# A change to a kernel

A Trainium2 kernel in raw Bass. Each change is traced through the code before it is run; then its result is given, and at the end why.

## The inputs

From the reference program:

~~~python
D_MODEL = 1024
BATCH = 1
SEQ = 1024
DEPTH = 2
DEC_BATCH = 8
DEC_SEQ = 16
PAST_LEN = 512
CHUNK = 64
EPS = 1e-6
N_AB = (DEPTH + 1) // 2
N_C = DEPTH // 2
DN_HEADS = 8
DN_DK = 64
DN_DV = 64
CONV_W = 4
DN_QKV = DN_HEADS * (2 * DN_DK + DN_DV)
GLA_HEADS = 8
GLA_DK = 32
GLA_DV = 64
GLA_RANK = 16
GLA_NORMALIZER = 16.0
AB_SIZES = (DN_HEADS * DN_DK, DN_HEADS * DN_DK, DN_HEADS * DN_DV,
            DN_HEADS, DN_HEADS, DN_HEADS * DN_DV,
            GLA_HEADS * GLA_DK, GLA_HEADS * GLA_DK, GLA_HEADS * GLA_DV,
            GLA_RANK, GLA_HEADS * GLA_DV)
AB_IN = sum(AB_SIZES)
AB_MIX = DN_HEADS * DN_DV + GLA_HEADS * GLA_DV
C_HEADS = 16
C_HD = 64
C_BAND_CHUNKS = 8
C_PAST = C_BAND_CHUNKS * CHUNK
C_BAND = C_PAST + CHUNK
MAX_REL = 128
D_FF = ((8 * D_MODEL // 3 + 255) // 256) * 256
kernel_name = 'hybrid_streaming_gdn_gla_chunkattn_step'
~~~

The reference program's inputs, by name, type and shape:

~~~text
x_prompt: float32 [1, 1024, 1024]
x_sample: float32 [8, 16, 1024]
state_dn_conv: float32 [1, 8, 3, 1536]
state_dn: float32 [1, 8, 8, 64, 64]
state_gla: float32 [1, 8, 8, 32, 64]
cache_c_k: float32 [1, 8, 512, 16, 64]
cache_c_v: float32 [1, 8, 512, 16, 64]
ab_norm: float32 [1, 1024]
ab_w_in: float32 [1, 1024, 3616]
dn_conv_w: float32 [1, 4, 1536]
dn_a_log: float32 [1, 8]
dn_dt_bias: float32 [1, 8]
dn_out_norm: float32 [1, 64]
gla_gk_w2: float32 [1, 16, 256]
gla_gk_b: float32 [1, 256]
gla_out_norm: float32 [1, 64]
ab_w_out: float32 [1, 1024, 1024]
c_norm: float32 [1, 1024]
c_w_qkv: float32 [1, 1024, 3072]
c_rel_bias: float32 [1, 16, 257]
c_w_out: float32 [1, 1024, 1024]
ffn_norm: float32 [2, 1024]
ffn_w_gu: float32 [2, 1024, 5632]
ffn_w_down: float32 [2, 2816, 1024]
final_norm: float32 [1024]
~~~

## The kernel

This version passes the check below. Parts that the changes do not touch are left out, as marked.

~~~python
from contextlib import ExitStack, contextmanager
import numpy as np
import concourse.bass as bass
from concourse import mybir
F32 = mybir.dt.float32
F32R = mybir.dt.float32r
U8 = mybir.dt.uint8
ALU = mybir.AluOpType
ACT = mybir.ActivationFunctionType
AX_X = mybir.AxisListType.X
ds = bass.ds
P = 128
D = 1024
KT = D // P
LP, BS, LS = 1024, 8, 16
T = LP + BS * LS
NT = T // P
NPT = LP // P
G, GN = 3, T // 3
# ... lines 20 to 75 left out
class Env:
    def __init__(self, nc, dram):
        self.nc, self.d = nc, dram
        self.top = ExitStack()
        self.scr = {}
        self.times = {}
# ... lines 82 to 85 left out
        before = self.nc.snapshot_sems()
# ... lines 87 to 103 left out
        return tuple(self.sb(ctx, f"{name}_{part}", [P, KT, T], F32R) for part in ("high", "low"))
    def keep_warm(self, count, bank=7):
        for _ in range(count):
            self.nc.tensor.matmul(self.PS[:, bank, :], self.ident, self.cf[:, 0:512], start=True, stop=True)
    def dram(self, name, shape, kind="Internal"):
        self.scr[name] = self.nc.dram_tensor(f"{name}_dram", shape, F32, kind=kind).ap()
        return self.scr[name]
class Part:
    def __init__(self, sync, gpsimd, tensor, scalar, vector, credits):
        self.sync, self.gpsimd, self.tensor, self.scalar, self.vector = sync, gpsimd, tensor, scalar, vector
        self.credits = credits
# ... lines 115 to 147 left out
def load_norm(e, hT, wraw, ws):
    nc, d, PS, xT, ident = e.nc, e.d, e.PS, e.xT, e.ident
# ... lines 150 to 158 left out
    TPG = GN // P
    SETS, ROOM = 3, 7
    row, rt = e.mix_row, e.mix_by_token
    with e.stage() as ctx:
# ... lines 163 to 169 left out
        x_in = [e.sem(ctx, f"x_in{t}") for t in range(NT)]
        w_in = [e.sem(ctx, f"w_conv_in{s}") for s in range(2)]
        (consts, rec_in, gains_in, gains_turned, gains_kept, masks_kept, eps_set, squared, rooted, inverted, spread, row_kept,
         turned, kept_first, kept_second, x_gained, high, low, saved, w_high, w_low) = e.sem(
# ... lines 174 to 187 left out
        def _(sp):
            def load(t):
                sp.dma_start(tok[:, t % ROOM], xp[tile(t)] if t < NPT else xs).then_inc(x_in[t], 16)
            def save(a, b):
# ... lines 192 to 194 left out
                sp.dma_start(saved_x[:, :, c], xT[:, :, c]).then_inc(saved, 16)
# ... lines 196 to 213 left out
        def _(pe):
# ... lines 215 to 226 left out
            for t in range(NT):
                pe.wait_ge(x_in[t], 16)
# ... lines 229 to 243 left out
        def _(act):
            def square(t):
                act.wait_ge(x_in[t], 16)
# ... lines 247 to 249 left out
                if t % TPG == TPG - 1:
# ... lines 251 to 253 left out
                    nc.scalar.activation(rt[:, c], ss[:, c], ACT.Sqrt, scale=1.0 / D, bias=eps[:, 0:1]).then_inc(rooted, 1)
            def keep_row(j):
                act.wait_ge(spread, j + 1)
                nc.scalar.copy(row[:, j * GN:(j + 1) * GN], row_bank(j)).then_inc(row_kept, 1)
            square(0)
            square(1)
            for t in range(NT):
                act.wait_ge(turned, 2 * t + 1)
                nc.scalar.copy(xT[:, 0:4, tile(t)], half(t, 0)).then_inc(kept_first, 1)
# ... lines 263 to 265 left out
                nc.scalar.copy(hi[:, :, tile(t)], gained[:, t % 2]).then_inc(high, 1)
# ... lines 267 to 270 left out
        def _(dve):
            def low_part(t):
                dve.wait_ge(high, t + 1)
                nc.vector.tensor_tensor(lo[:, :, tile(t)], gained[:, t % 2], hi[:, :, tile(t)], ALU.subtract).then_inc(low, 1)
# ... lines 275 to 278 left out
            for t in range(NT):
                dve.wait_ge(turned, 2 * t + 2)
                nc.vector.tensor_copy(xT[:, 4:8, tile(t)], half(t, 1)).then_inc(kept_second, 1)
                if t >= 2:
                    dve.wait_ge(low, t - 1)
# ... lines 284 to 297 left out
        def _(pool):
            pool.wait_ge(x_in[TPG], 16)
            for s in range(2):
                pool.dma_start(wraw[:, s], wv[:, :, s * P:(s + 1) * P]).then_inc(w_in[s], 16)
            for s in range(2):
# ... lines 303 to 305 left out
                nc.gpsimd.tensor_tensor(ws[:, s, 1], wraw[:, s], ws[:, s, 0], ALU.subtract).then_inc(w_low, 1)
def product_split(nc, PS, banks, w, src, kts, between=None):
# ... lines 308 to 317 left out
def split_tile(e, pool, i, s, raw, ws, w_in, mm, high, split, ahead=0):
# ... lines 319 to 322 left out
    e.nc.gpsimd.tensor_copy(ws[:, s, 0], raw[:, s]).then_inc(high, 1)
    pool.wait_ge(high, n + 1)
# ... lines 325 to 330 left out
class Normed:
    def __init__(self, e, ctx, gain, hT):
        at = list(e.gain_of).index(gain) * KT
        self.e, self.nc, self.PS, self.xT = e, e.nc, e.PS, e.xT
        self.gain, self.hT = e.gains[:, at:at + KT], hT
        self.row, self.by_token = e.norm_row, e.norm_by_token
        self.eps = e.sb(ctx, "norm_eps", [P, 1])
        (self.eps_set, self.summed, self.rooted, self.inverted, self.spread, self.kept, self.high, self.low) = e.sem(
            ctx, "norm_eps_set", "norm_summed", "norm_rooted", "norm_inverted", "norm_spread", "norm_row_kept", "hT_high",
            "hT_low")
    def bank(self, j):
        return self.PS[:, 7 - j % 2, 0:GN]
    def sums(self, pe):
        for t in range(NT):
            m = self.nc.tensor.matmul(self.PS[:, 6, t:t + 1], self.row[:, t * P:(t + 1) * P], self.e.ones[:, 0:1],
                                      start=True, stop=True)
        m.then_inc(self.summed, 1)
# ... lines 348 to 356 left out
    def high_part(self, act, k):
        self.nc.scalar.activation(self.hT[0][:, k], self.xT[:, k], ACT.Copy, scale=self.gain[:, k:k + 1]).then_inc(self.high, 1)
    def high_piece(self, act, j, k):
        c = slice(j * GN, (j + 1) * GN)
        self.nc.scalar.activation(self.hT[0][:, k, c], self.xT[:, k, c], ACT.Copy, scale=self.gain[:, k:k + 1]).then_inc(self.high, 1)
    def root(self, act):
        act.wait_ge(self.eps_set, 1)
        act.wait_ge(self.summed, 1)
        self.nc.scalar.activation(self.by_token[:], self.PS[:, 6, 0:NT], ACT.Sqrt, scale=1.0 / D, bias=self.eps[:, 0:1]
                                  ).then_inc(self.rooted, 1)
    def keep_group(self, act, j):
        act.wait_ge(self.spread, j + 1)
        self.nc.scalar.copy(self.row[:, j * GN:(j + 1) * GN], self.bank(j)).then_inc(self.kept, 1)
    def set_eps(self, dve):
        self.nc.vector.memset(self.eps[:], EPS).then_inc(self.eps_set, 1)
    def low_part(self, dve, k):
        dve.wait_ge(self.high, k + 1)
        self.nc.vector.scalar_tensor_tensor(out=self.hT[1][:, k], in0=self.xT[:, k], scalar=self.gain[:, k:k + 1],
                                            in1=self.hT[0][:, k], op0=ALU.mult, op1=ALU.subtract).then_inc(self.low, 1)
    def low_piece(self, dve, j, k):
        c = slice(j * GN, (j + 1) * GN)
        dve.wait_ge(self.high, j * KT + k + 1)
        self.nc.vector.scalar_tensor_tensor(out=self.hT[1][:, k, c], in0=self.xT[:, k, c], scalar=self.gain[:, k:k + 1],
                                            in1=self.hT[0][:, k, c], op0=ALU.mult, op1=ALU.subtract).then_inc(self.low, 1)
# ... lines 381 to 383 left out
def ffn(e, ctx, w_gu, w_down, hT, norm, raw, w, room, wd, act_t, seam=None, follow=None):
    nc, d, PS, xT, ident = e.nc, e.d, e.PS, e.xT, e.ident
    wv = w_gu.rearrange("(k p) n -> p k n", p=P)
    final = follow is None
    TPG = GN // P
    ahead = int(seam is not None)
# ... lines 390 to 412 left out
    def group(j):
        return slice(j * GN, (j + 1) * GN)
# ... lines 415 to 446 left out
    def gpsimd(pool):
# ... lines 448 to 465 left out
        def split_next(n):
# ... lines 467 to 470 left out
            p.tensor_tensor(w[:, n, 1], raw[:, n], w[:, n, 0], ALU.subtract).then_inc(follow.w_low, 1)
# ... lines 472 to 476 left out
        def add_square_piece(j, n):
# ... lines 478 to 480 left out
            p.tensor_tensor(row[:, group(j)], row[:, group(j)], part[:, n % 2], ALU.add).then_inc(sq_added, 1)
# ... lines 482 to 499 left out
    def tensor(pe):
        def gate_up(i, f, first=False):
            for s, banks in enumerate((A, B)):
# ... lines 503 to 509 left out
                def weights(k):
                    if first and s == 0:
                        pe.wait_ge(norm.low, k + 1)
# ... lines 513 to 517 left out
        def first_gate():
            pe.wait_ge(gu_split, 1)
            for j in range(G):
                seam.wait_group(pe, j)
                for k in range(KT):
                    pe.wait_ge(norm.low, j * KT + k + 1)
# ... lines 524 to 608 left out
    def scalar(act):
# ... lines 610 to 625 left out
        def square(n):
# ... lines 627 to 631 left out
            nc.scalar.activation(row[:] if n == 0 else squares[n % 2], xT[:, n], ACT.Square).then_inc(x_squared, 1)
        def square_piece(j, n):
# ... lines 634 to 637 left out
            nc.scalar.activation(part[:, n % 2] if n else row[:, group(j)], x, ACT.Square).then_inc(x_squared, 1)
# ... lines 639 to 672 left out
    def vector(dve):
# ... lines 674 to 682 left out
        def activation(i, f, between=None):
            dve.wait_ge(gu_mm, i * 4 + f * 2 + 3)
            dve.wait_ge(act_lo, i * 2 + f + 1)
            nc.vector.tensor_tensor(groups(sg), groups(row[:]), PS[:, A:A + G, 0:GN], ALU.mult).then_inc(gate_scaled, 1)
# ... lines 687 to 690 left out
            nc.vector.tensor_tensor(groups(sg), groups(sg), PS[:, B:B + G, 0:GN], ALU.mult).then_inc(multiplied, 1)
# ... lines 692 to 695 left out
        def add_piece(j, n):
            dve.wait_ge(down_mm, DOWN0 + j * KT + n + 1)
            x = xT[:, n, group(j)]
            nc.vector.tensor_tensor(x, x, PS[:, (j * KT + n) % BANKS, 0:GN], ALU.add).then_inc(x_added, 1)
# ... lines 700 to 763 left out
class Follow:
    def __init__(self, norm, view, w_high, w_low, load):
        self.norm, self.view, self.w_high, self.w_low, self.load = norm, view, w_high, w_low, load
        self.wait_bank = self.wait_squares = self.wait_room = None
class Seam:
    def __init__(self, gu_split, hi_done, wait_group, wait_squares, wait_last):
        self.gu_split, self.hi_done = gu_split, hi_done
        self.wait_group, self.wait_squares, self.wait_last = wait_group, wait_squares, wait_last
def project_add(e, ctx, w, src, pair, ws, raw, sq, next_view, next_raw, norm):
    nc, PS, xT, row = e.nc, e.PS, e.xT, e.norm_row
    wv = w.rearrange("(k p) n -> p k n", p=P)
    hi, lo = pair
    in0, in1, high, split, src_high, src_low, mm, mm_part, added, squared, sq_added, gu_split, hi_done = e.sem(
# ... lines 777 to 802 left out
    def tensor(pe):
        def multiply(i, s, first=False):
            pe.wait_ge(split, i * 2 + s + 1)
            pe.wait_ge(added, i * 2 + s + 1)
# ... lines 807 to 811 left out
        def multiply_last():
            pe.wait_ge(split, KT)
            pe.wait_ge(added, KT)
# ... lines 815 to 833 left out
    def scalar(act):
# ... lines 835 to 837 left out
        for n in range(LAST):
            act.wait_ge(added, n + 3)
            if n > 2:
                act.wait_ge(sq_added, n - 2)
            nc.scalar.activation(sq[:, n % 2] if n else row[:], xT[:, n], ACT.Square).then_inc(squared, 1)
        act.wait_ge(sq_added, KT - 3)
        for j in range(G):
# ... lines 845 to 847 left out
            act.wait_ge(added, KT + 2 + j)
            c = slice(j * GN, (j + 1) * GN)
            nc.scalar.activation(sq[:, 1, c], xT[:, LAST, c], ACT.Square).then_inc(squared, 1)
            for k in range(3, KT):
                norm.high_piece(act, j, k)
    def vector(dve):
# ... lines 854 to 862 left out
        for n in range(LAST):
            dve.wait_ge(mm, n + 3)
            b = 3 * (n % 2)
            nc.vector.tensor_tensor(groups(xT[:, n]), groups(xT[:, n]), PS[:, b:b + G, 0:GN], ALU.add).then_inc(added, 1)
# ... lines 867 to 869 left out
        for j in range(G):
            wait_product(dve, j)
            x = xT[:, LAST, j * GN:(j + 1) * GN]
            nc.vector.tensor_tensor(x, x, PS[:, 3 + j, 0:GN], ALU.add).then_inc(added, 1)
# ... lines 874 to 886 left out
    def dve_credits(dve):
        dve.sem_inc(added, 2)
    def wait_group(pe, j):
        pe.wait_ge(added, KT + 1)
    def wait_squares(pe):
        pe.wait_ge(sq_added, KT - 2 + G)
    def wait_last(pe):
        pe.wait_ge(added, KT + 1 + G)
# ... lines 895 to 897 left out
def conv_projection(e, ctx, hT, wraw, ws, rest_raw):
    nc, d, PS, ident = e.nc, e.d, e.PS, e.ident
# ... lines 900 to 915 left out
    (state_in, state_turned, state_kept, w0, w1, mm, raw_ready, state_put, conv_step, conv_done, gathered, silu_done,
     turned, tok_ready, squared, ss_done, stored0, stored1, rows_out, new_turned, new_kept, pad, w_high, w_low) = e.sem(
# ... lines 918 to 940 left out
    def gpsimd(pool):
        pool.sem_inc(squared, 2)
        pool.sem_inc(w_high, 2)
        pool.sem_inc(w_low, 2)
        def square(i, s):
# ... lines 946 to 960 left out
        def split(i, s, more=True):
            split_tile(e, pool, i, s, wraw, ws, w_in, mm, w_high, w_low, 1)
            if more:
                pool.wait_ge(w_low, i * 2 + s + 1)
# ... lines 965 to 984 left out
    def tensor(pe):
# ... lines 986 to 1004 left out
        def multiply(i, s, between=None):
            pe.wait_ge(w_low, i * 2 + s + 1)
# ... lines 1007 to 1059 left out
    def vector(dve):
# ... lines 1061 to 1066 left out
        def keep_raw(i, s):
# ... lines 1068 to 1072 left out
            nc.vector.tensor_tensor(raws[:, s, :, o:], PS[:, b + 2, LP - 2 * GN:GN].rearrange("p (b l) -> p b l", b=BS),
                                    row[:, LP:T].rearrange("p (b l) -> p b l", b=BS), ALU.mult).then_inc(raw_ready, 1)
# ... lines 1075 to 1102 left out
        def sums(i, s):
            n = i * 2 + s
            dve.wait_ge(squared, n + 3)
            nc.vector.reduce_sum(e.ss[:, :, ds(n * 2, 2)], sq[:, s].rearrange("p (t h c) -> p t h c", t=NT, h=2),
                                 AX_X).then_inc(ss_done, 1)
# ... lines 1108 to 1138 left out
    done = ConvDone(weights_read, weights_in, misc_read, sums_done, turned_kept, misc_ready, rows_stored)
    return Part(sync, gpsimd, tensor, scalar, vector,
                dict(gpsimd=nothing, tensor=nothing, scalar=nothing, vector=nothing)), done
class ConvDone:
    def __init__(self, weights_read, weights_in, misc_read, sums_done, turned_kept, misc_ready, rows_stored):
        self.weights_read, self.weights_in, self.misc_read, self.sums_done = weights_read, weights_in, misc_read, sums_done
        self.turned_kept, self.misc_ready, self.rows_stored = turned_kept, misc_ready, rows_stored
def rest_projection(e, ctx, hT, raw, out, ws_first, base, done):
    nc, d, PS, ident, misc = e.nc, e.d, e.PS, e.ident, e.misc
# ... lines 1148 to 1164 left out
    w_high, w_low, mm, copied = e.sem(ctx, "w_high", "w_low", "rest_mm", "rest_copied")
# ... lines 1166 to 1185 left out
    def gpsimd(pool):
        def load(b, h):
            k = slice(h * KH, (h + 1) * KH)
            pool.dma_start(raw[:, h], wv[:, k, COLS[b]:COLS[b] + 512]).then_inc(w_in[h], 16)
        for b in range(4):
            for q in range(4):
# ... lines 1192 to 1196 left out
                if b == 0 and q == 0:
                    done.weights_in(pool)
                    done.weights_read(pool)
                if b == 0 and q == 2:
                    done.misc_read(pool)
                    done.sums_done(pool)
                if b == 1 and q == 0:
                    done.turned_kept(pool)
                    done.rows_stored(pool)
# ... lines 1206 to 1208 left out
                nc.gpsimd.tensor_tensor(piece(b, 1, q), src, piece(b, 0, q), ALU.subtract).then_inc(w_low, 1)
                if b < 3 and q % 2:
                    pool.wait_ge(w_low, n + 1)
                    load(b + 1, h)
    def sync(sp):
        done.sums_done(sp)
        done.rows_stored(sp)
# ... lines 1216 to 1224 left out
    def tensor(pe):
        def row_tile(b, t, k):
            n = b * NT + t
            c = slice(t * P, (t + 1) * P)
# ... lines 1229 to 1233 left out
        def token_products():
            done.misc_ready(pe)
# ... lines 1236 to 1245 left out
        done.turned_kept(pe)
        for q in range(4):
            pe.wait_ge(w_low, q + 1)
# ... lines 1249 to 1252 left out
        for b in range(4):
            for t in range(3 if b == 0 else 0, NT):
                pe.wait_ge(copied, b * NT + t - 2)
                for k in range(KT):
                    if t == 0 and k % 2 == 0:
                        pe.wait_ge(w_low, b * 4 + k // 2 + 1)
# ... lines 1259 to 1295 left out
    def vector(dve):
        done.sums_done(dve)
        nc.vector.memset(eps[:], EPS).then_inc(eps_set, 1)
        done.rows_stored(dve)
# ... lines 1300 to 1330 left out
class Tally:
    def __init__(self, sem, per):
        self.sem, self.per = sem, per
    def wait(self, eng, k, n=None):
        if k >= 0:
            eng.wait_ge(self.sem, k * self.per + (self.per if n is None else n))
def recurrences(e, ctx, at_, ahead):
    nc, d, PS, ident, c = e.nc, e.d, e.PS, e.ident, e.const
    qkv, rest = e.scr["qkv"], e.scr["rest"]
# ... lines 1340 to 1400 left out
    S = sb("dn_state", [P, H // 2, 2, DK])
# ... lines 1402 to 1452 left out
    def blocks(b0, rows=slice(0, P), w=Q):
        return PS[rows, b0, 0:H * w].rearrange("p (h t) -> p h t", h=H)
    def quad(b):
        return slice(Q * b, Q * b + Q)
    def of_parity(ap, x):
        return ap.rearrange("p m (q y l) -> p m q y l", y=2, l=LS)[:, :, :, x]
    def dn_rows(h):
        return slice(DK * (h % 2), DK * (h % 2) + DK), h // 2
    def gla_rows(h):
        return slice(GK * (h % 4), GK * (h % 4) + GK), h // 4
# ... lines 1463 to 1473 left out
    def each(turn):
        for n in range(-1, NT + 1):
            turn(n if 0 <= n < NT else None, n + 1 if n + 1 < NT else None, n - 1 if n >= 1 else None)
    def sync(sp):
        def load(k):
            t = order[k]
            r = slice(t * P, (t + 1) * P)
# ... lines 1481 to 1508 left out
        def store_keys(x):
            i, b = divmod(x, BS // 2)
            sp.wait_ge(keys_kept, x + 1)
            sp.dma_start(e.scr["kT"][i][:, 2 * b:2 * b + 2], keys(x).rearrange("p (b r) -> p b r", b=2)
                         ).then_inc(keys_out[x % 3], 16)
        def store_rows(s):
            o_ready.wait(sp, s)
            go_kept.wait(sp, s)
            sp.dma_start(e.scr["o"][order[s] * P:(order[s] + 1) * P], ob[:, s % 2]).then_inc(o_out[s % 2], 16)
        def turn(i, n, s):
            if i == NT - 1:
# ... lines 1520 to 1524 left out
                ahead.load_rows(sp, 0)
                ahead.load_rows(sp, 1)
                ahead.load_gains(sp)
                for x in units(i):
                    store_keys(x)
                    if x + 3 < NU:
                        load_keys(x + 3)
                    if x == units(i)[3]:
# ... lines 1533 to 1542 stand in the diff
                load(n + 1)
            c_ = i if i is not None else -1
            for x in units(c_):
                store_keys(x)
            if s != NT - 1:
                for x in units(c_ + 1)[:3]:
                    load_keys(x)
# ... lines 1550 to 1552 left out
                         .rearrange("b p v -> p b v")).then_inc(states_in, 16)
        for m in range(2):
            sp.dma_start(GSs[:, m], d["state_gla"][0].rearrange("b h k v -> b (h k) v")[:, m * P:(m + 1) * P]
                         .rearrange("b p v -> p b v")).then_inc(states_in, 16)
        each(turn)
        s_added.wait(sp, NT - 1)
        gs_added.wait(sp, NT - 1)
# ... lines 1560 to 1565 stand in the diff
    def gpsimd(pool):
        tt_ = nc.gpsimd.tensor_tensor
        def spread(k):
            upto = c("upto_s" if sample(k) else "upto_p")
            g = col(e.gdn, k)
            dec_sum.wait(pool, k - 1)
# ... lines 1572 to 1626 left out
        def turn(i, n, s):
# ... lines 1628 to 1635 left out
        each(turn)
    def tensor(pe):
# ... lines 1638 to 1673 left out
        def gram(k, moving, done):
# ... lines 1675 to 1677 left out
            x.then_inc(done.sem, 1)
# ... lines 1679 to 1734 left out
        def z_half(k):
            t64_ready.wait(pe, k)
            l32_put.wait(pe, k)
            for h in range(H):
                x = mm(blocks(0, slice(64, P), 64)[:, h], bt[0:64, k % 2, h, 64:P], tt64[:, h], start=True, stop=True)
            x.then_inc(z64_mm.sem, 1)
        def du_half(k):
            z64_kept.wait(pe, k)
            diag_put.wait(pe, k)
            for h in range(H):
                x = mm(blocks(0, slice(0, 64), 64)[:, h], z64[64:P, h], u[64:P, k % 2, h, 64:P], start=True, stop=True)
            x.then_inc(du64_mm.sem, 1)
        def pairs(k, r):
# ... lines 1748 to 1758 left out
            for x, j in enumerate(jobs):
                for m in range(2):
                    for h in range(4):
                        rows = slice(GK * h, GK * h + GK)
# ... lines 1763 to 1779 left out
        def sample_reads(src, states, nrows, bank, first=False):
            tiles_ = P // nrows
            for x in range(2):
                for m in range(H // tiles_):
                    for b in range(B):
                        for r in range(tiles_):
                            rows = slice(nrows * r, nrows * r + nrows)
                            y = mm(PS[quad(b), bank + r, m * DK:(m + 1) * DK], src[rows, x, m, quad(b)],
                                   states[rows, m, 2 * b + x], start=(first and x == 0 and m == 0), stop=(x == 1),
# ... lines 1789 to 1929 left out
        def turn(i, n, s):
# ... lines 1931 to 2003 left out
    def scalar(act):
# ... lines 2005 to 2016 left out
        def keep_z_half(k):
            z64_mm.wait(act, k)
            du64_mm.wait(act, k - 1)
            copy(z64[64:P], blocks(0, slice(64, P), 64)).then_inc(z64_kept.sem, 1)
# ... lines 2021 to 2112 left out
        def last_turn(i, s):
# ... lines 2114 to 2117 left out
            ahead.square(act, 0)
# ... lines 2119 to 2121 left out
            ahead.root(act, 0)
# ... lines 2123 to 2125 left out
            ahead.square(act, 1)
# ... lines 2127 to 2129 left out
            ahead.root(act, 1)
# ... lines 2131 to 2134 left out
            ahead.high(act, 0)
            ahead.square(act, 2)
            ahead.root(act, 2)
            keep_w(i)
            ahead.high(act, 1)
        def turn(i, n, s):
# ... lines 2141 to 2153 left out
            if s == NT - 1:
                ahead.weight(act, 0)
                ahead.high(act, 2)
# ... lines 2157 to 2181 left out
        each(turn)
    def vector(dve):
# ... lines 2184 to 2219 left out
        def merge64(k):
            du64_mm.wait(dve, k)
            v.tensor_copy(u[0:64, k % 2, :, 64:P], blocks(0, slice(0, 64), 64)).then_inc(u_done.sem, 1)
# ... lines 2223 to 2304 left out
        def add_state(k):
            s_mm.wait(dve, k)
            sd_ready.wait(dve, k)
            for h in range(2):
                r = slice(h * DK, (h + 1) * DK)
                x = tt_(S[r, :, h], Sd[r, :, h], PS[r, 6, :].rearrange("p (m h v) -> p m h v", m=4, h=2)[:, :, h], ALU.add)
            x.then_inc(s_added.sem, 1)
        def add_gla_state(k):
            gst_mm.wait(dve, k)
            gsd_ready.wait(dve, k)
            for h in range(4):
                r = slice(h * GK, (h + 1) * GK)
# ... lines 2317 to 2339 left out
        def last_turn(i, s):
# ... lines 2341 to 2345 left out
            ahead.sums(dve, 0)
            put_level(i, 3)
            output(s)
            ahead.gate(dve, 0)
            put_level(i, 4)
            ahead.sums(dve, 1)
# ... lines 2352 to 2354 left out
            ahead.gate(dve, 1)
            place(i, 1)
            merge64(i)
            ahead.low(dve, 0)
            place(i, 2)
            ahead.sums(dve, 2)
            place(i, 3)
            ahead.gate(dve, 2)
        def turn(i, n, s):
# ... lines 2364 to 2369 left out
            if s == NT - 1:
                ahead.low(dve, 1)
# ... lines 2372 to 2378 left out
            if s is not None:
# ... lines 2380 to 2382 left out
                if s == NT - 1:
                    ahead.low(dve, 2)
# ... lines 2385 to 2405 left out
        each(turn)
# ... lines 2407 to 2411 left out
    def read(eng):
        gst_mm.wait(eng, NT - 1)
    def banks_read(eng):
        for x in (go_kept, o_ready, s_added, gs_added):
            x.wait(eng, NT - 1)
# ... lines 2417 to 2420 left out
        for s in range(3):
            eng.wait_ge(keys_out[s], 16 * len(range(s, NU, 3)))
    ahead.done = Done(rows_stored, read, banks_read, stored)
    return Part(sync, gpsimd, tensor, scalar, vector,
                dict(gpsimd=nothing, tensor=nothing, scalar=nothing, vector=nothing))
class Done:
# ... lines 2427 to 2434 stand in the diff
def mixer_out(e, ctx, hT, at_):
    nc, d, PS, ident, xT = e.nc, e.d, e.PS, e.ident, e.xT
    NH, WIDTH, TPG = 2 * H, 2 * H * DK, GN // P
    hi, lo = [x[:].rearrange("p k t -> p (k t)").rearrange("p (g k t) -> p g k t", g=G, k=KT) for x in hT]
    wv = d["ab_w_out"][0].rearrange("(k p) n -> p k n", p=P)
    w_hi = [e.at("w_mix_high", [P, KT, P], at_["w_mix"][2 * n], F32R) for n in range(KT)]
    w_lo = [e.at("w_mix_low", [P, KT, P], at_["w_mix"][2 * n + 1], F32R) for n in range(KT)]
    rows = e.at("mix_rows", [P, 2, WIDTH], at_["mix_rows"])
    gate = e.at("gate_rows", [P, 2, WIDTH], at_["gate_rows"])
    sq = e.at("o_sq", [P, WIDTH], at_["o_sq"])
    part = e.at("x_sq", [P, 2, GN], at_["x_sq"])
    gain = e.at("head_gains", [P, 2], at_["head_gains"])
    ss = e.at("o_ss", [P, 2, NH], at_["o_ss"])
    eps = e.at("o_eps", [P, 1], at_["o_eps"])
    o_in, gate_in = e.sem(ctx, "o_in0", "o_in1"), e.sem(ctx, "gate_in0", "gate_in1")
    w_in = [e.sem(ctx, f"w_in{n}") for n in range(KT)]
    x_in = [e.sem(ctx, f"x_in{n}") for n in range(KT)]
    (gain_in, eps_set, squared, summed, rooted, inverted, normed, gated, turned, high, low, w_high, w_low,
     mm, added, x_squared, sq_added) = e.sem(
# ... lines 2454 to 2460 stand in the diff
        return slice(j * GN, (j + 1) * GN)
    def tiles(j):
        return range(j * TPG, (j + 1) * TPG)
    def turned_bank(t, h):
        return PS[:, 1 + h if t < TPG else 4 + t % 2 * 2 + h, :].rearrange("p (k t) -> p k t", k=4)
    def oT_half(part_, t, h):
# ... lines 2467 to 2473 stand in the diff
            sp.wait_ge(turned, 2 * (t - 1))
        sp.dma_start(rows[:, t % 2], e.scr["o"][t * P:(t + 1) * P]).then_inc(o_in[t % 2], 16)
        if t >= 2:
            sp.wait_ge(gated, t - 1)
        sp.dma_start(gate[:, t % 2], e.scr["rest"][t * P:(t + 1) * P, 0:2].rearrange("t g c -> t (g c)")
                     ).then_inc(gate_in[t % 2], 16)
    def load_gains(sp):
# ... lines 2481 to 2489 stand in the diff
            ahead.done.banks_read(pe)
        for h in range(2):
            if 0 < t < TPG:
                pe.wait_ge(low, (t - 1) * 2 + h + 1)
            elif t >= TPG + 2:
                pe.wait_ge(low, (t - 2) * 2 + h + 1)
# ... lines 2496 to 2498 left out
    def weight(act, n):
        act.wait_ge(w_in[n], 16)
        if n >= 6:
            ahead.done.read(act)
        nc.scalar.copy(w_hi[n][:], w_raw[:, n]).then_inc(w_high, 1)
    def square_o(act, t):
        act.wait_ge(o_in[t % 2], 16 * (t // 2 + 1))
        if t:
            act.wait_ge(summed, t)
        nc.scalar.activation(sq[:], rows[:, t % 2], ACT.Square).then_inc(squared, 1)
    def root(act, t):
        act.wait_ge(eps_set, 1)
        act.wait_ge(summed, t + 1)
        nc.scalar.activation(ss[:, t % 2], ss[:, t % 2], ACT.Sqrt, scale=1.0 / DK, bias=eps[:, 0:1]).then_inc(rooted, 1)
    def high_part(act, t):
        if t == 0:
            act.wait_ge(gain_in, 16 * 4)
        if t == TPG:
            ahead.done.read(act)
            ahead.done.banks_read(act)
            ahead.done.stored(act)
        for h in range(2):
            act.wait_ge(turned, 2 * t + h + 1)
            nc.scalar.activation(oT_half(hi, t, h), turned_bank(t, h), ACT.Copy, scale=gain[:, h:h + 1]).then_inc(high, 1)
    def sums(dve, t):
        if t == 0:
            nc.vector.memset(eps[:], EPS).then_inc(eps_set, 1)
        dve.wait_ge(squared, t + 1)
        nc.vector.reduce_sum(ss[:, t % 2], heads(sq[:]), AX_X).then_inc(summed, 1)
    def norm_gate(dve, t):
        s = t % 2
        dve.wait_ge(rooted, t + 1)
        nc.vector.reciprocal(ss[:, s], ss[:, s]).then_inc(inverted, 1)
        dve.wait_ge(inverted, t + 1)
        o = heads(rows[:, s])
        nc.vector.tensor_tensor(o, o, bc(ss[:, s].rearrange("p (h o) -> p h o", o=1), (P, NH, DK)), ALU.mult
                                ).then_inc(normed, 1)
        dve.wait_ge(normed, t + 1)
        dve.wait_ge(gate_in[s], 16 * (t // 2 + 1))
        nc.vector.tensor_tensor(rows[:, s], rows[:, s], gate[:, s], ALU.mult).then_inc(gated, 1)
    def low_part(dve, t):
        for h in range(2):
            if t == 0:
                dve.wait_ge(gain_in, 16 * 4)
# ... lines 2543 to 2556 stand in the diff
        for n in range(KT):
            pool.wait_ge(w_high, n + 1)
            nc.gpsimd.tensor_tensor(w_lo[n][:], w_raw[:, n], w_hi[n][:], ALU.subtract).then_inc(w_low, 1)
    def tensor(pe):
        def product(j, n):
            if j == 0:
# ... lines 2563 to 2570 stand in the diff
                                         (lo if p == 1 else hi)[:, j, k], start=(k == 0 and p == 0),
                                         stop=(k == KT - 1 and p == 2))
            m.then_inc(mm, 1)
        for j in range(G):
            for n in range(KT):
# ... lines 2576 to 2582 stand in the diff
            if n == 0:
                out = e.norm_row[:, group(j)]
            else:
                if j or n >= 3:
                    act.wait_ge(sq_added, j * (KT - 1) + max(n - 2, 0))
                out = part[:, n % 2]
# ... lines 2589 to 2597 stand in the diff
                if j + 1 < G and n in (2, 4, 6):
                    high_part(act, tiles(j + 1)[n // 2 - 1])
    def vector(dve):
# ... lines 2601 to 2608 stand in the diff
            dve.wait_ge(x_squared, j * KT + n + 1)
            if n > 1:
# ... lines 2611 to 2627 stand in the diff
                        low_part(dve, t)
        add_square(G - 1, KT - 1)
    def nothing(eng):
        return None
    return Part(sync, gpsimd, tensor, scalar, vector,
                dict(gpsimd=nothing, tensor=nothing, scalar=nothing, vector=nothing)), ahead
def middle_places(x, row, high, low, rest, consts, decays):
# ... lines 2635 to 2644 left out
    stack(high, ("upto_g", 4096), ("decay", 4096), ("gla_states", 4096),
          ("k_decayed", 4096), ("v_beta", 4096), ("minus_wT", 2048), ("gla_q_exp", 3072), ("gla_k_decayed", 3072),
          ("dn_state", 2048), ("gla_state", 2048), ("states_decayed", 4096))
    stack(low, ("tile_qkv", 6144), ("tile_gla_qk", 2048), ("gla_k_exp", 1024), ("q_normed", 3072),
# ... lines 2649 to 2660 left out
def qkv_projection(e, ctx, hT, norm, wraw, ws, wv_first, cols):
    nc, d, PS, ident = e.nc, e.d, e.PS, e.ident
    wv = d["c_w_qkv"][0].rearrange("(k p) n -> p k n", p=P)
    qk, vr = e.scr["qk"], e.scr["v"]
# ... lines 2665 to 2669 left out
    w_high, w_low, w0, w1, mm, kept, turned, kcopied, st0, st1, kst0, kst1 = e.sem(
        ctx, "w_high", "w_low", "wqk_in0", "wqk_in1", "qk_mm", "qk_kept", "k_turned", "k_copied", "qk_stored0", "qk_stored1",
# ... lines 2672 to 2676 left out
    def load_v(pool, n):
        pool.dma_start(vraw[:, n % 2], wv[:, 2 * n:2 * n + 2, 2 * D:2 * D + 512]).then_inc(v_in[n], 16)
    def load(pool):
        for s in range(2):
            pool.wait_ge(w_low, s + 1)
# ... lines 2682 to 2684 left out
    follow = Follow(norm, wv, w_high, w_low, load)
    def gpsimd(pool):
        def split_v(n):
            k = slice(2 * n, 2 * n + 2)
# ... lines 2689 to 2695 left out
        with pool.Fori(1, NB // 2 - 1) as i:
            for s in range(2):
                split_tile(e, pool, i, s, wraw, ws, w_in, mm, w_high, w_low, 1)
                pool.wait_ge(w_low, i * 2 + s + 1)
# ... lines 2700 to 2702 left out
        for s in range(2):
            split_v(2 * s)
            split_v(2 * s + 1)
            split_tile(e, pool, NB // 2 - 1, s, wraw, ws, w_in, mm, w_high, w_low, 1)
# ... lines 2707 to 2723 left out
    def tensor(pe):
        def multiply(i, s, first=False, between=None):
            pe.wait_ge(w_low, i * 2 + s + 1)
            pe.wait_ge(kept, i * 2 + s + 1)
            def weights(k):
                if first:
                    pe.wait_ge(norm.low, k + 1)
                return ws[:, s, 0, k], ws[:, s, 1, k]
            product_split(nc, PS, 3 * s, weights, parts(hT), range(KT), between).then_inc(mm, 1)
        def turn(i, s):
# ... lines 2734 to 2740 left out
        def sums():
            follow.wait_squares(pe)
            norm.sums(pe)
# ... lines 2744 to 2747 left out
        multiply(0, 0, True, {6: sums})
# ... lines 2749 to 2754 left out
        with pe.Fori(0, NB // 4 - 1) as i:
            multiply(i + NB // 4, 1)
            turn(i, 0)
            multiply(i + NB // 4 + 1, 0)
            turn(i, 1)
        multiply(NB // 2 - 1, 1)
        turn(NB // 4 - 1, 0)
        turn(NB // 4 - 1, 1)
        pe.wait_ge(kcopied, 2 * (NB // 2) + 4)
        e.keep_warm(2)
    def scalar(act):
        norm.root(act)
# ... lines 2767 to 2775 left out
    def vector(dve):
# ... lines 2777 to 2779 left out
        with dve.Fori(0, NB // 4) as i:
            for s in range(2):
                dve.wait_ge(mm, i * 2 + s + 3)
                dve.wait_ge(stored[s], (i + 1) * 16)
                nc.vector.scalar_tensor_tensor(out=groups(cols[:, s]), in0=PS[:, 3 * s:3 * s + G, 0:GN],
                                               scalar=float(HD) ** -0.5, in1=r, op0=ALU.mult, op1=ALU.mult
                                               ).then_inc(kept, 1)
        with dve.Fori(0, NB // 4) as i:
            for s in range(2):
# ... lines 2789 to 2791 left out
                nc.vector.tensor_tensor(groups(cols[:, s]), r, PS[:, 3 * s:3 * s + G, 0:GN], ALU.mult
# ... lines 2793 to 2808 left out
def v_projection(e, hT, w_first, raw, w_tiles):
    nc, d, PS = e.nc, e.d, e.PS
# ... lines 2811 to 2813 left out
    with e.stage() as ctx:
# ... lines 2815 to 2820 left out
        in0, in1, w_high, w_low, mm, copied, s0, s1 = e.sem(
            ctx, "wv_in0", "wv_in1", "w_high", "w_low", "v_mm", "v_copied", "v_out0", "v_out1")
# ... lines 2823 to 2830 left out
        def _(pool):
            def load(n):
                pool.dma_start(raws[:, n % 2], wv[:, 2 * n:2 * n + 2, 2 * D + 512:3 * D]).then_inc(w_in[n % 2], 16)
            load(0)
            load(1)
            for n in range(KQ):
                k = slice(n % 2 * 2, n % 2 * 2 + 2)
# ... lines 2838 to 2841 left out
                nc.gpsimd.tensor_tensor(to[:, 1, k], raws[:, n % 2], to[:, 0, k], ALU.subtract).then_inc(w_low, 1)
                if n + 2 < KQ:
                    pool.wait_ge(w_low, n + 1)
# ... lines 2845 to 2850 left out
        def _(sp):
            sp.dma_start(ext[:, 127:RL], d["bias_falling"][0]).then_inc(b_in, 16)
            sp.wait_ge(b_ext, 1)
            sp.dma_start(e.scr["bias"], ext[:]).then_inc(b_out, 16)
            sp.wait_ge(b_out, 16)
            windows = bass.AP(e.scr["bias"].tensor, 127, [[RL, CH], [-1, P], [1, 2 * P]])
            sp.dma_start(e.scr["near"], windows).then_inc(windows_out, 16)
            for n, (j, t) in enumerate(order):
                c = slice(j * 512, (j + 1) * 512)
                sp.wait_ge(copied, n + 1)
                sp.dma_start(e.scr["v"][t * P:(t + 1) * P, c], out[:, n % 2]).then_inc(stored[n % 2], 16)
# ... lines 2862 to 2868 left out
        def _(pe):
            for n, (j, t) in enumerate(order):
                if n >= 4:
                    pe.wait_ge(copied, n - 3)
                for k in range(KT):
                    if j and t == 0 and k % 2 == 0:
                        pe.wait_ge(w_low, k // 2 + 1)
                    c = slice(t * P, (t + 1) * P)
# ... lines 2877 to 2890 left out
def attention(e, oT):
    nc, d, PS, ident, c = e.nc, e.d, e.PS, e.ident, e.const
# ... lines 2893 to 2924 left out
    with e.stage() as ctx:
        qh = e.sb(ctx, "q_pair", [P, 2, T])
        kh = e.sb(ctx, "k_pair", [P, 2, T])
# ... lines 2928 to 2959 left out
        def _(sp):
            for i in range(NPAIR):
# ... lines 2962 to 2964 left out
                sp.dma_start(qh[:, s], e.scr["qk"][i]).then_inc(qk_in[s], 16)
                sp.dma_start(kh[:, s], e.scr["qk"][i + NPAIR]).then_inc(qk_in[s], 16)
                for hp in range(2):
                    sp.dma_start(bias[:, s, hp, 3 * P:5 * P], e.scr["near"][i * 2 + hp]).then_inc(near_in[s], 16)
                sp.dma_start(vh[:, s], e.scr["v"].rearrange("(t p) c -> p t c", p=P)[:, :, i * P:(i + 1) * P]
                             ).then_inc(v_in[s], 16)
                sp.dma_start(kct[:, s], e.scr["kT"][i]).then_inc(kct_in[s], 16)
# ... lines 2972 to 2976 left out
                for hp in range(2):
                    for b in range(4):
                        r = 2 * LS * b + LS * hp
                        sp.dma_start(near[r:r + LS, s], e.scr["near"][i * 2 + hp][0:LS, 0:NS]).then_inc(rows_in[s], 16)
        @block.tensor
        def _(pe):
# ... lines 2983 to 3021 left out
            def turn(g):
# ... lines 3023 to 3236 left out
def build_program(nc, d, where, widths):
    e = Env(nc, d)
    with e.top as top:
# ... lines 3240 to 3243 left out
        e.PS = top.enter_context(nc.psum_tensor("PS", [P, 8, 512], F32))
# ... lines 3245 to 3264 left out
        with ExitStack() as ctx:
# ... lines 3266 to 3273 left out
                e.xT = e.sb(first, "xT", [P, KT, T])
# ... lines 3275 to 3279 left out
            with e.stage() as both:
                conv, done = conv_projection(e, both, hT, wraw, ws, rest_raw)
                together(e, both, conv, rest_projection(e, both, hT, rest_raw, rows, ws_half, base, done))
        spot = e.place()
        e.xT = e.sb(top, "xT", [P, KT, T])
# ... lines 3285 to 3288 left out
        with ExitStack() as ctx:
            high = e.place()
# ... lines 3291 to 3348 left out
~~~

## The check

Each version is built for the chip and then run in the instruction-level simulator with its race detector on. The run must end, and the outputs must be finite and agree with the reference within bounds. A version can fail by a data race, a semaphore race, a deadlock, NaN or inf, wrong values, a read of memory that it has not written, or a refusal by the build. The simulator fills memory that was never written with NaN and refuses most reads of bytes that still belong to an earlier tile.

## Change 1, to the kernel above

~~~diff
--- before.py
+++ after.py
@@ -1533,10 +1533,16 @@
                         store_rows(s)
                 ahead.load_rows(sp, 2)
                 wt_mm.wait(sp, i)
-                ahead.load_weights(sp)
+                ahead.load_weights(sp, 0, 4)
+                ahead.load_rows(sp, 3)
+                ahead.load_weights(sp, 4, 6)
+                ahead.load_x(sp, 0, 0)
+                ahead.load_weights(sp, 6, KT)
                 return
             if s is not None:
                 store_rows(s)
+            if s == NT - 1:
+                ahead.load_x(sp, 1, 0)
             if s == 1:
                 sample_states_out()
             if n is not None and n + 1 < NT:
@@ -1560,6 +1566,7 @@
         for h in range(2):
             r = slice(h * DK, (h + 1) * DK)
             sp.dma_start(d["dn_p"][0, 0].rearrange("(m h) k v -> h k m v", h=2)[h], S[r, :, h]).then_inc(states_out, 16)
+        ahead.load_x(sp, 2, 0)
         for h in range(4):
             r = slice(h * GK, (h + 1) * GK)
             sp.dma_start(d["gla_p"][0, 0].rearrange("(m h) k v -> h k m v", h=4)[h], GS[r, :, h]).then_inc(states_out, 16)
@@ -2427,8 +2434,8 @@
     def __init__(self, rows_stored, read, banks_read, stored):
         self.rows_stored, self.read, self.banks_read, self.stored = rows_stored, read, banks_read, stored
 class Ahead:
-    def __init__(self, load_rows, load_gains, load_weights, turn, square, root, high, weight, sums, gate, low):
-        self.load_rows, self.load_gains, self.load_weights = load_rows, load_gains, load_weights
+    def __init__(self, load_rows, load_gains, load_weights, load_x, turn, square, root, high, weight, sums, gate, low):
+        self.load_rows, self.load_gains, self.load_weights, self.load_x = load_rows, load_gains, load_weights, load_x
         self.turn, self.square, self.root, self.high, self.weight = turn, square, root, high, weight
         self.sums, self.gate, self.low = sums, gate, low
         self.done = None
@@ -2454,7 +2461,7 @@
         ctx, "head_gain_in", "o_eps_set", "o_squared", "o_summed", "o_rooted", "o_inverted", "o_normed",
         "o_gated", "o_turned", "oT_high", "oT_low", "w_high", "w_low", "out_mm", "out_added", "x_squared",
         "x_sq_added")
-    w_raw = xT[:].rearrange("p k t -> p (k t)")[:, 0:KT * D].rearrange("p (n k c) -> p n k c", n=KT, k=KT)
+    w_raw = xT[:].rearrange("p k t -> p (k t)")[:, D:D + KT * D].rearrange("p (n k c) -> p n k c", n=KT, k=KT)
     def heads(ap):
         return ap.rearrange("p (h v) -> p h v", v=DK)
     def group(j):
@@ -2467,7 +2474,7 @@
         c = t % TPG * P
         return part_[:, t // TPG, 4 * h:4 * h + 4, c:c + P]
     def product_bank(j, n):
-        return PS[:, (j * KT + n) % 3, 0:GN]
+        return PS[:, (j * KT + n) % 4, 0:GN]
     def load_rows(sp, t):
         ahead.done.rows_stored(sp, t)
         if t >= 2:
@@ -2481,9 +2488,17 @@
         for m, head_gain in enumerate((d["dn_out_norm"], d["gla_out_norm"])):
             for r in range(P // DK):
                 sp.dma_start(gain[r * DK:(r + 1) * DK, m:m + 1], head_gain.rearrange("n c -> c n")).then_inc(gain_in, 16)
-    def load_weights(sp):
-        for n in range(KT):
+    def load_weights(sp, first, end):
+        for n in range(first, end):
             sp.dma_start(w_raw[:, n], wv[:, :, n * P:(n + 1) * P]).then_inc(w_in[n], 16)
+    def load_x(sp, n, part_):
+        c = slice(GN, T) if part_ else group(0)
+        read = -(-(n * T + c.stop - D) // D)
+        if read > 0:
+            sp.wait_ge(w_low, read)
+        if part_:
+            sp.wait_ge(added, n + 1)
+        sp.dma_start(xT[:, n, c], e.scr["xT"][n * P:(n + 1) * P, c]).then_inc(x_in[n], 16)
     def turn(pe, t):
         pe.wait_ge(gated, t + 1)
         if t in (TPG, TPG + 1):
@@ -2543,14 +2558,17 @@
             dve.wait_ge(high, 2 * t + h + 1)
             nc.vector.scalar_tensor_tensor(out=oT_half(lo, t, h), in0=turned_bank(t, h), scalar=gain[:, h:h + 1],
                                            in1=oT_half(hi, t, h), op0=ALU.mult, op1=ALU.subtract).then_inc(low, 1)
-    ahead = Ahead(load_rows, load_gains, load_weights, turn, square_o, root, high_part, weight, sums, norm_gate, low_part)
+    ahead = Ahead(load_rows, load_gains, load_weights, load_x, turn, square_o, root, high_part, weight, sums, norm_gate, low_part)
     def sync(sp):
-        load_rows(sp, TPG)
         load_rows(sp, TPG + 1)
+        for n in range(3, KT):
+            load_x(sp, n, 0)
+        load_rows(sp, TPG + 2)
         for n in range(KT):
-            sp.wait_ge(w_low, min(n + 2, KT))
-            sp.dma_start(xT[:, n], e.scr["xT"][n * P:(n + 1) * P]).then_inc(x_in[n], 16)
-        for t in range(TPG + 2, NT):
+            load_x(sp, n, 1)
+            if n == 4:
+                load_rows(sp, 2 * TPG)
+        for t in range(2 * TPG + 1, NT):
             load_rows(sp, t)
         ahead.done.stored(sp)
     def gpsimd(pool):
@@ -2563,8 +2581,10 @@
                 pe.wait_ge(w_low, n + 1)
             if n == 0:
                 pe.wait_ge(low, 2 * TPG * (j + 1))
-            if j * KT + n >= 3:
-                pe.wait_ge(added, j * KT + n - 2)
+            if j == 0 and n == 3:
+                ahead.done.banks_read(pe)
+            if j * KT + n >= 4:
+                pe.wait_ge(added, j * KT + n - 3)
             for k in range(KT):
                 for p in range(3):
                     m = nc.tensor.matmul(product_bank(j, n), w_lo[n][:, k] if p == 2 else w_hi[n][:, k],
@@ -2576,7 +2596,7 @@
                 product(j, n)
                 if j + 1 < G and n in (2, 4, 6):
                     turn(pe, tiles(j + 1)[n // 2 - 1])
-        e.keep_warm(2, 3)
+        e.keep_warm(2)
     def scalar(act):
         def square(j, n):
             act.wait_ge(added, j * KT + n + 1)
@@ -2589,9 +2609,12 @@
             nc.scalar.activation(out, xT[:, n, group(j)], ACT.Square).then_inc(x_squared, 1)
         for n in range(1, KT):
             weight(act, n)
+            if n == 4:
+                square_o(act, TPG)
+                root(act, TPG)
         for j in range(G):
             for n in range(KT):
-                if j + 1 < G and n in (1, 3, 5):
+                if j + 1 < G and n in (1, 3, 5) and (j or n > 1):
                     square_o(act, tiles(j + 1)[n // 2])
                     root(act, tiles(j + 1)[n // 2])
                 square(j, n)
@@ -2601,8 +2624,8 @@
         tt_ = nc.vector.tensor_tensor
         def add(j, n):
             dve.wait_ge(mm, j * KT + n + 1)
-            if j == 0:
-                dve.wait_ge(x_in[n], 16)
+            if j < 2:
+                dve.wait_ge(x_in[n], 16 * (j + 1))
             x = xT[:, n, group(j)]
             tt_(x, x, product_bank(j, n), ALU.add).then_inc(added, 1)
         def add_square(j, n):
@@ -2611,17 +2634,20 @@
                 dve.wait_ge(sq_added, j * (KT - 1) + n - 1)
             acc = e.norm_row[:, group(j)]
             tt_(acc, acc, part[:, n % 2], ALU.add).then_inc(sq_added, 1)
+        sums(dve, TPG)
+        norm_gate(dve, TPG)
         for j in range(G):
             for n in range(KT):
                 t = tiles(j + 1)[(n - 1) // 2] if j + 1 < G and 0 < n < 7 else None
-                if t is not None and n % 2:
+                made = t == TPG and n % 2
+                if t is not None and n % 2 and not made:
                     sums(dve, t)
                 add(j, n)
                 if n > 1:
                     add_square(j, n - 1)
                 if j and n == 0:
                     add_square(j - 1, KT - 1)
-                if t is not None:
+                if t is not None and not made:
                     if n % 2:
                         norm_gate(dve, t)
                     else:
~~~

### Trace

1. The diff, in order.
   - Recurrence `sync`, last turn: `load_weights` is cut into 0-4, 4-6 and 6-8, with `load_rows(sp, 3)` and `load_x(sp, 0, 0)` between. `load_x(1, 0)` comes in the turn with `s == NT - 1`, and `load_x(2, 0)` between the state stores.
   - `Ahead` takes `load_x`.
   - `w_raw` moves in `xT` from columns 0:8192 to 1024:9216.
   - `product_bank` goes from three banks to four, 0-3.
   - `load_x` is new (`w_low`, `added`, `x_in`).
   - Mixer `sync` is reordered.
   - PE: `banks_read` before product 3, the `added` distance becomes 4, and `keep_warm` moves to bank 7.
   - ACT: tile 3's `square_o` and `root` move into the weight loop.
   - DVE: `x_in` has two levels, and tile 3's `sums` and `norm_gate` go first.

2. Names and arithmetic. T = 1152, GN = 384, KT = 8, NT = 9, TPG = 3. `xT` has 9216 columns, so 1024 + 8192 ends exactly at 9216. The `Ahead(...)` call passes `load_x` in the place where the constructor takes it. `-(-(a) // D)` is a ceiling.

3. Does `load_x` overwrite weights not yet split? Weight m lies at columns 1024(m+1) to 1024(m+2).
   - Part 0: n=0 is 0-384, read = 0, no overlap. n=1 is 1152-1536, read = 1 (weight 0). n=2 is 2304-2688, read = 2. n=3 is 3456-3840, read = 3. n=7 is 8064-8448, read = 8 (7424/1024 rounded up), covering weights 6 and 7.
   - Part 1: n=0 is 384-1152, read = 1. n=6 ends at 8064, read = 7. n=7 ends at 9216, read = 8.

   `w_low` n+1 is raised by the Pool subtraction that reads `w_raw[:, n]`, and that instruction follows `pool.wait_ge(w_high, n + 1)`, so the ACT copy has read it too. Every overlap is covered.

4. Are the two increments of one `x_in[n]` ordered? Part 1 waits `added` n+1. That `added` follows DVE's wait on `x_in[n]` 16. The second DMA is therefore issued only after the first reached its full 16, as the Trainium skill's DMA page demands for a shared semaphore. `add(1, n)` waits 32, and `add(2, n)` follows on DVE after that wait. The two parts write disjoint columns, 0-384 and 384-1152.

5. Can SP stop at `load_rows(sp, 3)` in the last turn? It needs `turned` 4 and `gated` 2. `ahead.gate(dve, 1)` is in DVE's `last_turn`, and rows 0 and 1 are already requested. `ahead.high(act, 1)` ends ACT's `last_turn` and itself waits `turned` 4, so PE has to reach `turn(1)` in that round without weights 4-7. Row slot 1 was read by square, gate and turn of tile 1, all behind those two waits. The body of `rows_stored` is left out; `store_rows(8)` comes later on SP, and tile 3's place in `order` is not printed. The old code already read rows 0-2 at this point. No printed line closes a cycle.

6. Can `load_x(1, 0)` or `load_x(2, 0)` stop SP? The first needs `w_low` 1. `ahead.weight(act, 0)` runs in ACT's turn with `s == NT - 1`, on weight 0 loaded in the preceding turn; then Pool's loop splits it. The second needs weight 1, copied at the head of mixer `scalar`. The wait that needs the remaining state stores, `ahead.done.stored(act)`, sits in `high_part` at t = 3, after the weight loop. SP then sends the gla states. No circle.

7. Mixer `sync` against ACT. `load_x(7, 0)` needs `w_low` 8, hence weight 7, hence ACT past n == 4. There `square_o(3)` needs row 3, already requested, and `root(3)` needs `summed` 4. DVE now issues `sums(dve, TPG)` first, which needs only `squared` 4. `norm_gate(3)` then gives `gated` 4. The moved ACT and DVE operations match in number: ACT skips j=0, n=1 through `(j or n > 1)`; DVE's `made` is true at n=1 only, so `low_part(3)` still runs at n=2.

8. Later rows by hand.
   - Row 4 needs `turned` 6 and `gated` 3: done in the recurrence stage.
   - Row 5 needs `turned` 8, PE's `turn(3)` after product (0, 2), which needs no `added`.
   - `load_x(0..4, 1)` need `added` 1 to 5. Before add (0, 4), DVE does `sums(4)`, with row 4 present.
   - Row 6 needs `turned` 10 (`turn(4)` after product (0, 4), whose bank needs `added` 1) and `gated` 5.
   - `load_x(5, 1)` needs `added` 6; before add (0, 5) DVE runs `sums(5)`, and row 5 was requested earlier.
   - Row 7 needs `turn(5)` at (0, 6); row 8 needs `turn(6)` at (1, 2).
   - Add (1, 0) waits `x_in[0]` 32, sent long before.

   The chain runs to the end.

9. PSUM. Index q uses bank q % 4 and waits `added` q-3, which is the add of q-4: q=4 waits 1, q=23 waits 20. Banks 1 and 2 also held turned tiles 0-2, closed by `low` 6 before product (0, 0). Bank 3 is new: `banks_read(pe)` precedes product (0, 3), and PE had already made the same wait in `turn(3)`. Do other recurrence readers of bank 3 escape it? The waits name the last tile's `go_kept`, `o_ready`, `s_added` and `gs_added`; the other readers are not printed. Is `keep_warm` safe? Product 23 sits in bank 3, while the warm-up now writes bank 7, whose last reader is tile 7's low part. PE waited `low` 18 before product (2, 0). That closes the collision described by the Trainium skill's PSUM page.

10. What else lies in `xT` during the recurrence? `middle_places` stacks middle buffers there, as `wt_mm.wait(sp, i)` before the weights suggests. Columns 0-8191 were already overwritten after this wait, so `load_x(0, 0)` and weights 0-6 land where old DMAs did. Columns 8192-9215 were formerly first written after `w_low` 8, behind `done.read`; now `load_weights(6, KT)` fills them after `wt_mm` alone. Could a live buffer sit in those 4096 bytes? The stack lines for `x` (2635-2644) are left out. The printed `high` stack sums to exactly 36864 bytes, which shows a full region there but says nothing of `x`. No printed line decides it.

11. Weighing. The overlaps, counts, banks and queue orders all close in the printed code. The riskiest printed access is the early `load_x` DMA over weight space, closed by `sp.wait_ge(w_low, read)`. The tail of `xT` stays an unproved exposure, which would be a race if a buffer there outlives `wt_mm`. The forecast is a pass, with that reservation.

Verdict before the run: it passes the check (chance of passing: 70 in 100).

### Result

The version passed the check. It also gave the right result on a Trainium2 chip.

## Why change 1 passed

A near version failed with a data race:

~~~text
RaceCondition: Single-core race (core 0)
WRITE(xT_2) without proper synchronization with prior op READ(xT_2) which is Pool instruction #245, but this WRITE is only synchronized with Pool instructions through #244. The current op is SDMA packets on HWDGE queue of SP (qSPDynamicHW) engines 0,1,2,3,4,5,6,7,8,9,10,11,12,13,14,15 (#256 on engine 0).
Prior Instruction I-3469 :  PL TensorTensor wait:S[w_high_3]>=7 out=[dt.float32r@w_mix_low_7_2740_set:[[1024, 128], [1, 1024]]] in=[dt.float32@xT_2_set+7168:[[9216, 128], [1, 1024]], dt.float32r@w_mix_high_7_2732_set:[[1024, 128], [1, 1024]]] op=AluOpType.subtract  update:S[w_low_3]++1
[cut]
~~~

From that version to this one:

~~~diff
--- before.py
+++ after.py
@@ -2494,6 +2494,9 @@
     def load_x(sp, n, part_):
         c = slice(GN, T) if part_ else group(0)
-        if n + part_:
-            sp.wait_ge(w_low, n + part_)
+        read = -(-(n * T + c.stop - D) // D)
+        if read > 0:
+            sp.wait_ge(w_low, read)
+        if part_:
+            sp.wait_ge(added, n + 1)
         sp.dma_start(xT[:, n, c], e.scr["xT"][n * P:(n + 1) * P, c]).then_inc(x_in[n], 16)
     def turn(pe, t):
@@ -2564,5 +2567,7 @@
         for n in range(KT):
             load_x(sp, n, 1)
-        for t in range(TPG + 3, NT):
+            if n == 4:
+                load_rows(sp, 2 * TPG)
+        for t in range(2 * TPG + 1, NT):
             load_rows(sp, t)
         ahead.done.stored(sp)
~~~

The easiest break is a DMA of `xT` landing on raw weights that Pool has not yet split. Weight m occupies columns 1024(m+1) to 1024(m+2). `load_x` derives its threshold from the end of its slice with `read = -(-(n * T + c.stop - D) // D)`, then waits `sp.wait_ge(w_low, read)`.

The near version waited `n + part_`. In the message the prior read is at `xT_2_set+7168` over 1024 elements with `S[w_high_3]>=7`, which is weight 6. The write is ordered only through #244, likely the subtraction of weight 5, so the wait was for 6. Two loads waited for 6. `load_x(5, 1)` ends at 6912, clear of weight 6. `load_x(6, 0)` writes 6912 to 7296 and overlaps it, so it is the likely writer; the message does not print its destination. The new formula gives 6272/1024 rounded up, 7. `load_x(7, 0)` was short too: it waited 7 and needs 8.

The rule follows from the code's layout, and the message enforces it. The added `sp.wait_ge(added, n + 1)` also keeps the two increments of `x_in[n]` apart; no message shows the run without it failing there.

The trace in hindsight. The forecast was right. Step 3 decided it by checking the threshold against the end of each slice that it lists. It lists part 0 for n = 0, 1, 2, 3 and 7 and skips n = 6, the likely failing load, though its formula gives the needed 7 there; n = 4 and 5 need 4 and 5.

No step that the forecast rests on proved false. Step 10 overstates one point: `load_weights(6, KT)` does not come after `wt_mm` alone, because `load_rows(sp, 3)` stands before it on SP and also waits `turned` 4 and `gated` 2, as step 5 says.

Steps 5 and 10 met left-out lines: the body of `rows_stored`, `order` and the `x` stack. Step 9 left the other bank 3 readers open. The run reports no deadlock from step 5 and no race in the tail of `xT` or in bank 3; the chip result was also right.

To carry over. When a DMA refills a buffer that also holds staged data with a different stride and offset, compute each wait from the last staged block that the slice overlaps, for every slice, not from the slice's index.
